# A change to a kernel

A Trainium2 kernel in Tile. Each change is traced through the code before it is run; then its result is given, and at the end why.

## The inputs

From the reference program:

~~~python
D_MODEL = 1024
BATCH = 1
SEQ = 1024
DEPTH = 1
CHUNK = 64
N_META = 16
BLOCK = math.gcd(N_META, CHUNK)
N_MIXERS = 2
N_LAYERS_A = (DEPTH + N_MIXERS - 1) // N_MIXERS
N_LAYERS_B = DEPTH // N_MIXERS
EPS = 1e-6
D_FF = 2816
A_HEADS = 8
A_DK = D_MODEL // 2 // A_HEADS
A_DV = D_MODEL // A_HEADS
A_CONV = 4
A_QK = A_HEADS * A_DK
A_V = A_HEADS * A_DV
A_COLS = 2 * A_QK + 2 * A_V + 2 * A_HEADS
B_HEADS = 8
B_DK = 128
B_DV = D_MODEL // B_HEADS
B_F = B_HEADS * B_DK
B_I = B_HEADS * B_DV
B_COLS = 2 * B_F + 2 * B_I
kernel_name = 'hybrid_mlstm_hgrn2_macaron_trunk'
_drawn_inputs = setup_inputs
def setup_inputs(seed: int = 0) -> dict:
    key = jax.random.key(seed)
    ks = jax.random.split(key, 16)
    f32 = jnp.float32
    x = jax.random.normal(ks[0], (BATCH, SEQ, D_MODEL), f32)
    meta_tokens = jax.random.normal(ks[1], (N_META, D_MODEL), f32)
    norm_gains = 1.0 + 0.1 * jax.random.normal(ks[2], (DEPTH, 6, D_MODEL), f32)
    ffn_w_in = jax.random.normal(ks[3], (DEPTH, 2, D_MODEL, 2 * D_FF), f32) * D_MODEL ** -0.5
    ffn_w_out = jax.random.normal(ks[4], (DEPTH, 2, D_FF, D_MODEL), f32) * D_FF ** -0.5
    a_w_in = jax.random.normal(ks[5], (N_LAYERS_A, D_MODEL, A_COLS), f32) * D_MODEL ** -0.5
    a_conv_w = jax.random.normal(ks[6], (N_LAYERS_A, A_CONV, 2 * A_QK), f32) * A_CONV ** -0.5
    a_conv_b = 0.01 * jax.random.normal(ks[7], (N_LAYERS_A, 2 * A_QK), f32)
    i_bias = 0.1 * jax.random.normal(ks[8], (N_LAYERS_A, A_HEADS), f32)
    f_bias_a = jnp.linspace(3.0, 6.0, A_HEADS, dtype=f32)[None, :] + 0.1 * jax.random.normal(ks[9], (N_LAYERS_A, A_HEADS), f32)
    a_gate_b = jnp.concatenate([i_bias, f_bias_a], axis=-1)
    a_w_out = jax.random.normal(ks[10], (N_LAYERS_A, A_V, D_MODEL), f32) * A_V ** -0.5
    b_w_in = jax.random.normal(ks[11], (N_LAYERS_B, D_MODEL, B_COLS), f32) * D_MODEL ** -0.5
    b_f_bias = 0.1 * jax.random.normal(ks[12], (N_LAYERS_B, B_F), f32)
    b_lb_raw = 0.5 * jax.random.normal(ks[13], (DEPTH, B_F), f32)
    b_g_norm = 1.0 + 0.1 * jax.random.normal(ks[14], (N_LAYERS_B, B_I), f32)
    b_w_out = jax.random.normal(ks[15], (N_LAYERS_B, B_I, D_MODEL), f32) * B_I ** -0.5
    return {'x': x, 'meta_tokens': meta_tokens, 'norm_gains': norm_gains, 'ffn_w_in': ffn_w_in,
            'ffn_w_out': ffn_w_out, 'a_w_in': a_w_in, 'a_conv_w': a_conv_w, 'a_conv_b': a_conv_b,
            'a_gate_b': a_gate_b, 'a_w_out': a_w_out, 'b_w_in': b_w_in, 'b_f_bias': b_f_bias,
            'b_lb_raw': b_lb_raw, 'b_g_norm': b_g_norm, 'b_w_out': b_w_out}
def setup_inputs(seed=0):
    import zlib
    import numpy as np
    out = dict(_drawn_inputs(seed))
    spreads = {}
    factors = {'a_conv_b': 3.946}
    for name, (base, spread) in spreads.items():
        noise = np.random.default_rng([zlib.crc32(name.encode()), seed]).standard_normal(out[name].shape)
        drawn = base * np.exp(spread * noise) if base else spread * noise
        out[name] = __import__('jax').numpy.asarray(drawn.astype(out[name].dtype))
    for name, factor in factors.items():
        out[name] = (out[name] * factor).astype(out[name].dtype)
    return out
~~~

## The kernel

This version passes the check below. Parts that the changes do not touch are left out, as marked.

~~~python
from collections import deque
from contextlib import ExitStack
import numpy as np
import concourse.bass as bass
import concourse.tile as tile
from concourse import mybir
from concourse._compat import with_exitstack
F32 = mybir.dt.float32
F32R = mybir.dt.float32r
BF16 = mybir.dt.bfloat16
I32 = mybir.dt.int32
AF = mybir.ActivationFunctionType
ALU = mybir.AluOpType
PSUM = bass.MemoryType.PSUM
DRAM = bass.MemoryType.DRAM
P = 128
KT = 8
D = 1024
NF = 22
NMETA = 16
T = 1040
HEADS = 8
# ... lines 23 to 28 stand in the diff
        self.i, self.n, self.meta, self.s0 = i, n, meta, s0
        self.subs = [(0, n)] if n <= 512 else [(0, n // 2), (n // 2, n - n // 2)]
    def part(self, s0, n):
        return Half(self.i, n, 0, self.s0 + s0)
@with_exitstack
def trunk(ctx: ExitStack, tc: tile.TileContext, xa, xb, w1, w2, wqk, wv, wog, wo, par, cst, out):
    nc = tc.nc
# ... lines 36 to 62 stand in the diff
    h2 = [dram.tile([P, KT, 512], F32, name=f"h2_{h.i}") for h in halves]
    vd = dram.tile([9, P, D], F32, name="vd")
# ... lines 65 to 84 stand in the diff
                    break
                except StopIteration:
                    tasks.popleft()
# ... lines 88 to 114 stand in the diff
        if done < n:
            w.append((done, n - done, n - 128))
        return w
    def rstd(src, n, scale, name, ret, fast=False, r=None, by_pool=0):
        acc = tmp(f"{name}_acc")
        for k in range(KT):
            if k == 0:
                act.square(acc[:, :n], src(k))
            else:
                sq = tmp(f"{name}_sq{k}")
                act.square(sq[:, :n], src(k))
                (vec if fast and k >= by_pool else pool).tensor_tensor(acc[:, :n], acc[:, :n], sq[:, :n], ALU.add)
# ... lines 127 to 133 left out
        ps = small.tile([P, 512], F32, name=f"{name}_ms", tag="ps")
        for j, (_, _, w0) in enumerate(win):
# ... lines 136 to 143 left out
        for _ in range(3):
# ... lines 145 to 149 left out
        for _ in range(1 if fast else 3):
# ... lines 151 to 153 left out
        for j in range(0, nw, 4):
            pb = small.tile([P, 512], F32, name=f"{name}_rb{j}", tag="ps")
            part = win[j : j + 4]
            for jj, (t0, m, w0) in enumerate(part):
                pe.matmul(
                    pb[:, jj * 128 : jj * 128 + m],
                    lhsT=y[:, j + jj : j + jj + 1].to_broadcast([P, P]),
                    rhs=ident[:, t0 - w0 : t0 - w0 + m],
                    start=True,
                    stop=True,
                )
            a, b = part[0][0], part[-1][0] + part[-1][1]
            act.copy(r[:, a:b], pb[:, : b - a])
        ret.append(r)
        yield
# ... lines 169 to 204 stand in the diff
        yield from rstd(lambda k: rs[:, k, b.s0 : e], n, scale, name, ret, fast)
        r = ret[0]
        for k in range(KT):
            y = rs[:, k, b.s0 : e]
            if fast:
                act.activation(y, y, AF.Copy, scale=gains[:, gi, k : k + 1])
        for k in (0, 1, 2, 3, 4, 7, 5, 6) if fast else range(KT):
            y = rs[:, k, b.s0 : e]
            if fast:
                (pool if k == 7 else vec).tensor_tensor(y, y, r[:, :n], ALU.mult)
            else:
                vec.scalar_tensor_tensor(y, y, gains[:, gi, k : k + 1], r[:, :n], ALU.mult, ALU.mult)
            (pool if not fast or k in (0, 2, 7) else vec).tensor_tensor(y, y, res(k), ALU.add)
            if not fast:
                queue.dma_start(out[b.i, :, k, b.s0 : e], y)
            elif k in (1, 3, 5, 6):
                j = k - k % 2
# ... lines 222 to 375 stand in the diff
            for c in range(0, n, 512):
                m = min(512, n - c)
                f = tmp(f"{name}_f")
                sp.dma_start(f[:p, :m], cst[:p, c0 + c : c0 + c + m])
                act.copy(t[:, c : c + m], f[:p, :m])
            return t
        idb = const("idb", 0, [P, P], BF16)
        mask = const("mask", 128, [P, P], BF16)
        selflat = const("sel", 256, [40, HEADS, P], F32R)
        sel = selflat.rearrange("p (h c) -> p h c", c=P)
        state = mc.tile([P, 4, 130], F32, name="state")
        halo = mc.tile([P, KT, 4], F32, name="halo")
        va = mc.tile([P, HEADS, 130], F32, name="va")
        pool.memset(va[:, :, 128:130], 1.0)
        mext = mc.tile([8, 530], F32, name="mext")
        mlast = mc.tile([8, 1], F32, name="mlast")
        pool.memset(mlast, 0.0)
        NM = mc.tile([40, 528], F32R, name="nm")
        WI = mc.tile([40, 512], F32R, name="wi")
        AE = mc.tile([40, 528], F32, name="ae")
        z40 = tmp("z40")
        pool.memset(z40[:40, :528], 0.0)
        act.copy(NM, z40[:40, :528])
        act.copy(WI, z40[:40, :512])
        pool.memset(AE, 0.0)
        pool.memset(halo, 0.0)
        def fm(h, name, every=2):
            w = next_w()
            ps = big.tile([P, 1024], F32, name=f"{name}_ps", tag="big")
            for k in range(KT):
                for pi, (wp_, xp_) in enumerate(PASSES):
# ... lines 407 to 413 stand in the diff
                        )
                if k % every == every - 1:
                    tick()
            return ps
        def psv(h, ps, p0=0, p1=P):
            if h.n > 512:
                return ps[p0:p1].rearrange("p (s c) -> p s c", s=2)[:, :, : h.n // 2]
# ... lines 421 to 423 left out
        def gates(h, gt, ps_of):
# ... lines 425 to 428 left out
            def part(j):
                return w[:, 40 * j : 40 * j + 8 * nc_].rearrange("p (c g) -> p c g", g=8)
# ... lines 431 to 469 left out
            prev = mext[:, o : o + 512].rearrange("p (c t) -> p c t", t=P)[:, :, 0:1].to_broadcast([8, 4, P])
# ... lines 471 to 476 left out
        def keys_queries(h):
            n = h.n
            for c in (4, 5, 6, 7, 0, 1, 2, 3):
# ... lines 480 to 484 left out
                ac = tmp("zacc")
                vec.tensor_scalar(
                    ac[:, :n], zc[:, 3 : 3 + n], convw[:, 3, c : c + 1], convb[:, c : c + 1], ALU.mult, ALU.add
                )
                for j in range(3):
                    vec.scalar_tensor_tensor(
                        ac[:, :n], zc[:, j : j + n], convw[:, j, c : c + 1], ac[:, :n], ALU.mult, ALU.add
                    )
                act.activation(R[h.i][:, c, :], ac[:, :n], AF.Silu)
        def values(h, parts):
# ... lines 495 to 501 stand in the diff
                    ps = small.tile([P, 512], F32, name="pv", tag="ps")
                    for k in range(KT):
                        for pi, (wp_, xp_) in enumerate(PASSES):
# ... lines 505 to 511 stand in the diff
                        if k % 4 == 3:
                            tick()
                    vt = tmp("vt")
                    act.copy(vt[:L, :VW], ps[:L, :VW])
                    sp.dma_start(vd[ci, :L, g * VW - 16 + v0 : (g + 1) * VW - 16], vt[:L, v0:VW])
                    if g == 0:
                        if not got:
                            gates_t = tmp("gates_t")
                            pool.memset(gates_t[:, :200], 0.0)
                        gt = gates_t[:, 40 * len(got) : 40 * len(got) + 40]
                        vec.tensor_copy(gt[:L, 0:8], vt[:L, 0:8])
                        vec.tensor_copy(gt[:L, 32:40], vt[:L, 8:16])
                        got.append((t0, L))
                if g == 0:
                    tasks.appendleft(gates(h, gates_t, got))
        def out_gates(h):
            n = h.n
            for c in range(KT):
                ps = fm(h, f"wog{h.i}_{c}")
                e = tmp("oge")
                act.activation(sbv(h, e[:, :n]), psv(h, ps), AF.Sigmoid)
                sp.dma_start(
                    ogd[4 * h.i : 4 * h.i + 4, :, c].rearrange("c p t -> p c t"),
                    e[:, h.meta : n].rearrange("p (c t) -> p c t", t=P),
                )
        def scan_chunk(h, c):
            meta = c < 0
            L = NMETA if meta else P
            t0 = 0 if meta else h.meta + c * P
            ci = 0 if meta else 1 + 4 * h.i + c
            qk = R[h.i]
            sp.dma_start(va[:L, :, 0:128], vd[ci, :L].rearrange("t (h v) -> t h v", h=HEADS))
            ps = small.tile([P, 512], F32, name="pat", tag="ps")
            pe.transpose(ps[:L, 0:40], AE[:, t0 : t0 + L], ident[:40, :40])
            at = mp.tile([P, 40], F32, name="at", tag="at")
            vec.tensor_copy(at[:L], ps[:L, 0:40])
            ps = small.tile([P, 512], F32, name="pkt", tag="ps")
            for j in range(4):
                pe.transpose(ps[:L, j * P : (j + 1) * P], qk[:, 4 + j, t0 : t0 + L], ident)
            kw = mp.tile([P, HEADS, DK], F32, name="kw", tag="kw", bufs=1)
            kwf = kw.rearrange("p h d -> p (h d)")
            act.copy(kwf[:L], ps[:L])
            yield
            if meta:
                pd = small.tile([P, 512], F32, name="pdm", tag="ps")
# ... lines 557 to 563 stand in the diff
                act.activation(wm[:L], wm[:L], AF.Exp)
                vec.tensor_tensor(kw[:L], kw[:L], wm[:L].unsqueeze(2).to_broadcast([L, HEADS, DK]), ALU.mult)
                yield
            else:
                o = c * P
                pw = small.tile([P, 512], F32, name="pw", tag="ps")
                for j in range(4):
# ... lines 571 to 573 left out
                qs = mp.tile([P, 4, P], F32, name="qs", tag="qs", bufs=1)
# ... lines 575 to 579 left out
                for g in range(2):
                    pd = small.tile([P, 512], F32, name="pdd", tag="ps")
# ... lines 582 to 604 left out
                for g, j0, G in ((0, 0, 3), (1, 0, 3), (0, 3, 1), (1, 3, 1)):
                    r0 = g * DK
                    pn = small.tile([P, 512], F32, name="pn", tag="ps")
                    hs = slice(2 * j0 + g, 2 * (j0 + G - 1) + g + 1, 2)
# ... lines 609 to 624 left out
            for j0 in (0, 3):
                pu = small.tile([P, 512], F32, name="pu_", tag="ps")
                js = range(j0, min(j0 + 3, 4))
                for j in js:
                    for e in range(2):
                        pe.matmul(pu[e * DK : (e + 1) * DK, (j - j0) * 129 : (j - j0 + 1) * 129],
                                  lhsT=kw[:L, 2 * j + e], rhs=va[:L, 2 * j + e, 0:129], start=True, stop=True)
                for j in js:
                    src = pu[:, (j - j0) * 129 : (j - j0 + 1) * 129]
                    if meta:
                        vec.tensor_copy(state[:, j, 0:129], src)
                    else:
                        vec.scalar_tensor_tensor(state[:, j, 0:129], state[:, j, 0:129], dec[:, j : j + 1], src,
                                                 ALU.mult, ALU.add)
            yield
            if meta:
                return
            og = wr.tile([P, KT, P], F32, name="og", tag="raw")
            sp.dma_start(og, ogd[4 * h.i + c])
            for g in range(2):
                py = small.tile([P, 512], F32, name="py", tag="ps")
                for hh in range(4):
                    pe.transpose(py[:, hh * P : (hh + 1) * P], yt[:, 4 * g + hh], ident)
                t = tmp("yo")
                tv = t[:, :512].rearrange("p (j t) -> p j t", j=4)
                vec.tensor_tensor(tv, py.rearrange("p (j t) -> p j t", j=4), og[:, 4 * g : 4 * g + 4], ALU.mult)
                split_to(xh[h.i][:, 0, 4 * g : 4 * g + 4, c * P : (c + 1) * P],
                         xh[h.i][:, 1, 4 * g : 4 * g + 4, c * P : (c + 1) * P], tv)
# ... lines 653 to 668 stand in the diff
        finish()
# ... lines 670 to 722 stand in the diff
    xt = x.reshape(T, KT, P).transpose(2, 1, 0)
    def tiles(w):
# ... lines 725 to 731 stand in the diff
    par = np.zeros((P, 104), np.float32)
    par[:, 0:48] = f["norm_gains"][0].reshape(6, KT, P).transpose(2, 0, 1).reshape(P, 48)
    par[:, 48:80] = f["a_conv_w"][0].reshape(4, KT, P).transpose(2, 0, 1).reshape(P, 32)
    par[:, 80:88] = f["a_conv_b"][0].reshape(KT, P).T
    par[:, 88:104] = f["a_gate_b"][0]
    cst = np.zeros((P, 1280 + 1056), np.float32)
    cst[:, 0:128] = np.eye(P)
    cst[:, 128:256] = np.where(np.arange(P)[:, None] <= np.arange(P)[None, :], 0.0, -1e30)
    for h in range(8):
        cst[[h, 32 + h], 256 + h * P : 256 + (h + 1) * P] = 1.0
    cst[0:8, 1280:] = 1.0
# ... lines 743 to 745 left out
        "xa": xt[:, :, :528], "xb": xt[:, :, 528:], "w1": w1, "w2": w2, "wqk": tiles(wa[:, 0:1024]), "wv": wv,
        "wog": tiles(wa[:, 2048:3072]), "wo": tiles(f["a_w_out"][0]), "par": par, "cst": cst,
    }
def kernel(**inputs):
# ... lines 750 to 753 left out
    args = [nc.dram_tensor(k, a.shape, mybir.dt.from_np(a.dtype), kind="ExternalInput").ap() for k, a in arrays.items()]
    args.append(nc.dram_tensor("out", (2, P, KT, 512), F32, kind="ExternalOutput").ap())
# ... lines 756 to 760 left out
~~~

## The check

Each version is built for the chip and then run in the instruction-level simulator with its race detector on. The run must end, and the outputs must be finite and agree with the reference within bounds. A version can fail by a data race, a semaphore race, a deadlock, NaN or inf, wrong values, a read of memory that it has not written, or a refusal by the build. The simulator fills memory that was never written with NaN and refuses most reads of bytes that still belong to an earlier tile. Tile gives a tile its slot at its first write; tiles of one tag take their slots in the order in which the code first writes them, while other ready work may be reordered; a deadlock over slots is found when the kernel is built. The race detector takes semaphore waits and drains, with what follows from them, as order. Queue order serves between TensorE's matmuls and transposes, except in the row-tile case below; on another engine it does not order a compute instruction's write after an earlier compute instruction's read, whatever the distance. It also counts as data races, when nothing orders them, two engines on one PSUM bank and 32-partition quadrant, reads included; two matmuls from different row tiles of one tiling mode into one bank and quadrant; and two Pool instructions in which different Q7 cores both read or both write the same 16 partitions, the cores being counted from each operand's start partition. A wait on an engine's compute instruction covers its earlier compute instructions. Most reads of SBUF or PSUM bytes last written under another tensor's name are refused, padding included.

## Change 1, to the kernel above

~~~diff
--- before.py
+++ after.py
@@ -23,6 +23,7 @@
 DK = 64
 EPS = 1e-6
 VW = 260
+SL = 520
 PASSES = ((0, 0), (0, 1), (1, 0))
 class Half:
     def __init__(self, i, n, meta=0, s0=0):
@@ -36,27 +37,28 @@
     vec, act, pool, pe, sp = nc.vector, nc.scalar, nc.gpsimd, nc.tensor, nc.sync
     cp = ctx.enter_context(tc.tile_pool(name="cp", bufs=1))
     slab = ctx.enter_context(tc.tile_pool(name="slab", bufs=1))
-    wr = ctx.enter_context(tc.tile_pool(name="wr", bufs=3))
-    ws = ctx.enter_context(tc.tile_pool(name="ws", bufs=4))
-    tp = ctx.enter_context(tc.tile_pool(name="tp", bufs=6))
+    wr = ctx.enter_context(tc.tile_pool(name="wr", bufs=4))
+    wc = ctx.enter_context(tc.tile_pool(name="wc", bufs=9))
+    tp = ctx.enter_context(tc.tile_pool(name="tp", bufs=8))
     st = ctx.enter_context(tc.tile_pool(name="st", bufs=2))
     big = ctx.enter_context(tc.tile_pool(name="big", bufs=2, space=PSUM))
     small = ctx.enter_context(tc.tile_pool(name="small", bufs=4, space=PSUM))
     dram = ctx.enter_context(tc.tile_pool(name="dram", bufs=1, space=DRAM))
+    def stage(name, side, bufs=1):
+        es = ExitStack()
+        return es, es.enter_context(tc.tile_pool(name=name, bufs=bufs, side=side, reuse_waits="tile"))
     A, B = Half(0, 528, NMETA), Half(1, 512, 0)
+    C, E = Half(0, 512), Half(1, 512)
     halves = [A, B]
-    hin = [xa, xb]
-    xh = [slab.tile([P, 2, KT, h.n], F32R, name=f"xh{h.i}") for h in halves]
     R = [slab.tile([P, KT, h.n], F32, name=f"r{h.i}") for h in halves]
-    def load_x(b, src, ks=range(0, KT, 2)):
-        for k in ks:
-            sp.dma_start(R[b.i][:, k : k + 2], src[:, k : k + 2])
+    xh = [None, None]
     pk = cp.tile([P, 104], F32, name="pk")
     gains = pk[:, 0:48].rearrange("p (i k) -> p i k", k=KT)
     convw = pk[:, 48:80].rearrange("p (j k) -> p j k", k=KT)
     convb = pk[:, 80:88]
     ident = cp.tile([P, P], F32, name="ident")
     ones = cp.tile([P, 1], F32, name="ones")
+    rn = [cp.tile([P, h.n], F32, name=f"rn{h.i}") for h in halves]
     vec.memset(ones, 1.0)
     act.activation(cp.tile([P, 1], F32, name="table"), ones, AF.Silu)
     h1 = [dram.tile([P, KT, 512], F32, name=f"h1_{h.i}") for h in halves]
@@ -65,20 +67,9 @@
     ogd = dram.tile([8, P, KT, P], F32, name="ogd")
     def tmp(name):
         return tp.tile([P, 532], F32, name=name, tag="tmp")
-    def load_w(src, name, wpool, rpool, pieces=1, **kw):
-        n = src.shape[-1]
-        raw = rpool.tile([P, 4 * VW], F32, name=f"{name}_raw", tag="raw")[:, :n]
-        w = wpool.tile([P, 2, n], F32R, name=name, tag="w", **kw)
-        for c in range(0, n, n // pieces):
-            c = slice(c, c + n // pieces)
-            sp.dma_start(raw[:, c], src[..., c])
-            act.copy(w[:, 0, c], raw[:, c])
-            vec.tensor_tensor(w[:, 1, c], raw[:, c], w[:, 0, c].bitcast(F32), ALU.subtract)
-        return w
     tasks = deque()
-    rate = [1]
     def tick(n=1):
-        for _ in range(n * rate[0]):
+        for _ in range(n):
             while tasks:
                 try:
                     next(tasks[0])
@@ -88,27 +79,106 @@
     def finish():
         while tasks:
             tick()
-    FB, F1, FT, FE = 16, 4, 16, 19
-    order = []
-    def ffn_order(li, first, joint, last):
-        return [(w1[li, f, :, j], f"w1_{li}_{f}_{j}") for f in (*first, *joint, *last) for j in range(2)]
+    def split_w(src, name):
+        n = src.shape[-1]
+        t = wc.tile([P, 2, SL], F32R, name=name, tag="w")
+        act.copy(t[:, 0, :n], src)
+        vec.tensor_tensor(t[:, 1, :n], src, t[:, 0, :n].bitcast(F32), ALU.subtract)
+        return t
+    def raw_w(src, name):
+        t = wr.tile([P, 2 * SL], F32, name=f"{name}_raw", tag="raw")[:, : src.shape[-1]]
+        sp.dma_start(t, src)
+        return t
+    class Plain:
+        raws = 1
+        def __init__(self, src, name):
+            self.src, self.name = src, name
+            n = src.shape[-1]
+            m = SL if n == 2 * SL else 512
+            self.cuts = [(c, min(c + m, n)) for c in range(0, n, m)]
+            self.slots = len(self.cuts)
+        def fetch(self):
+            self.raw = raw_w(self.src, self.name)
+        def prep(self):
+            return [split_w(self.raw[:, a:b], f"{self.name}_{a}") for a, b in self.cuts]
+        frees = 1
+    class Pair:
+        def __init__(self, li, f, tag, sums):
+            self.li, self.f, self.name, self.sums = li, f, f"w1{tag}_{li}_{f}", sums
+            self.s = None
+        def fetch(self):
+            self.g, self.u = (raw_w(w1[self.li, self.f, :, j], f"{self.name}_{j}") for j in range(2))
+        def part(self, i):
+            g, u = self.g, self.u
+            if i in (0, 1):
+                return g[:, 512 * i : 512 * i + 512]
+            if i == 3:
+                return u[:, 512:1024]
+            if self.s is None:
+                self.s = s = [self.sums.tile([P, 512], F32, name=f"{self.name}_s{j}", tag=f"s{j}") for j in range(4)]
+                pool.tensor_tensor(s[0], u[:, 0:512], u[:, 512:1024], ALU.add)
+                pool.tensor_tensor(s[1], s[0], g[:, 0:512], ALU.subtract)
+                pool.tensor_tensor(s[3], g[:, 512:1024], s[1], ALU.subtract)
+                pool.tensor_tensor(s[2], g[:, 0:512], u[:, 0:512], ALU.subtract)
+            return self.s[{4: 0, 5: 1, 6: 2, 2: 3}[i]]
+    class Product:
+        slots = 1
+        def __init__(self, pair, i):
+            self.pair, self.i = pair, i
+            self.raws = 2 if i == 0 else 0
+            self.frees = 2 if i == 3 else 0
+        def fetch(self):
+            if self.i == 0:
+                self.pair.fetch()
+        def prep(self):
+            return [split_w(self.pair.part(self.i), f"{self.pair.name}_p{self.i}")]
+    AHEAD = 8
+    order, fetched, ready = deque(), deque(), deque()
+    held, limit = [0, 0], [4]
+    def fetch():
+        while order and held[0] + order[0].raws <= limit[0]:
+            e = order.popleft()
+            e.fetch()
+            held[0] += e.raws
+            fetched.append(e)
+    def next_w():
+        while True:
+            fetch()
+            if not fetched or (ready and held[1] + fetched[0].slots > AHEAD):
+                break
+            e = fetched.popleft()
+            ready.append((e.prep(), e.slots))
+            held[0] -= e.frees
+            held[1] += e.slots
+        w, n = ready.popleft()
+        held[1] -= n
+        return w
+    def first_phase_order(li, fs, tag, sums):
+        prev = None
+        for f in fs:
+            pair = Pair(li, f, tag, sums)
+            order.extend(Product(pair, i) for i in (0, 1, 4))
+            if prev:
+                order.append(Product(prev, 3))
+            order.extend(Product(pair, i) for i in (5, 2, 6))
+            prev = pair
+        order.append(Product(prev, 3))
+    def second_phase_order(li, fs, tag):
+        c = slice(fs[0] * P, (fs[-1] + 1) * P)
+        order.extend(Plain(w2[li, d, :, c], f"w2{tag}_{li}_{fs[0]}_{d}") for d in range(KT))
+    GROUPS = [range(0, 6), range(6, 12), range(12, 17), range(17, 22)]
+    def ffn_order(li, tag, sums, again=False):
+        for g in GROUPS:
+            first_phase_order(li, g, tag, sums)
+            second_phase_order(li, g, tag)
+        if again:
+            second_phase_order(li, GROUPS[-1], f"{tag}x")
     def qkv_order(i):
-        return [(wqk[c], f"wqk{i}_{c}") for c in (4, 5, 6, 7, 0, 1, 2, 3)]
+        order.extend(Plain(wqk[c], f"wqk{i}_{c}") for c in (4, 5, 6, 7, 0, 1, 2, 3))
     def v_order(i, parts):
-        return [(wv[g, j], f"wv{i}_{g}_{j}") for g in parts for j in range(2)]
+        order.extend(Plain(wv[g, j], f"wv{i}_{g}_{j}") for g in parts for j in range(2))
     def sq_order(w, nm):
-        return [(w[c], f"{nm}_{c}") for c in range(KT)]
-    order += ffn_order(0, [*range(F1), *range(F1)], range(F1, FT), [*range(FT, NF), *range(FT, NF)])
-    order += v_order(0, range(4)) + qkv_order(0) + sq_order(wog, "wog0")
-    order += qkv_order(1) + v_order(1, (1, 2)) + sq_order(wo, "wo0") + v_order(1, (0, 3)) + sq_order(wog, "wog1")
-    order += ffn_order(1, [*range(FB), *range(FB)], range(FB, FT), [*range(FT, NF), *range(FT, NF), *range(FE, NF)])
-    loaded = deque()
-    ahead = [0]
-    def next_w(pieces=1):
-        while order and len(loaded) < 1 + ahead[0]:
-            src, name = order.pop(0)
-            loaded.append(load_w(src, name, ws, wr, pieces))
-        return loaded.popleft()
+        order.extend(Plain(w[c], f"{nm}_{c}") for c in range(KT))
     def windows(n):
         w = [(t, 128, t) for t in range(0, n - 127, 128)]
         done = len(w) * 128
@@ -169,36 +239,59 @@
     def split_to(dst_hi, dst_lo, src):
         act.copy(dst_hi, src)
         vec.tensor_tensor(dst_lo, src, dst_hi.bitcast(F32), ALU.subtract)
-    def pre_norm(b, gi, name, fast=False):
-        ret = []
-        n, e = b.n, b.s0 + b.n
-        yield from rstd(lambda k: R[b.i][:, k, b.s0 : e], n, 1.0, name, ret, fast)
-        r = ret[0]
+    def split_x(b, gi, dst, name):
+        n, r = b.n, rn[b.i]
         for k in range(KT):
             t = tmp(f"{name}_x{k}")
-            vec.scalar_tensor_tensor(
-                t[:, :n], R[b.i][:, k, b.s0 : e], gains[:, gi, k : k + 1], r[:, :n], ALU.mult, ALU.mult
-            )
-            split_to(xh[b.i][:, 0, k, b.s0 : e], xh[b.i][:, 1, k, b.s0 : e], t[:, :n])
-            yield
-    def post_norm(b, gi, scale, res, name):
+            vec.scalar_tensor_tensor(t[:, :n], R[b.i][:, k, :n], gains[:, gi, k : k + 1], r[:, :n], ALU.mult, ALU.mult)
+            split_to(dst[:, 0, k, :n], dst[:, 1, k, :n], t[:, :n])
+            yield
+    def combine_x(b, gi, dst, name, fast=False):
+        n, r, m = b.n, rn[b.i], b.n // 2
+        eng = vec if fast else pool
+        for k in range(4):
+            q = []
+            for j in (k, k + 4):
+                t = tmp(f"{name}_x{j}")
+                vec.scalar_tensor_tensor(
+                    t[:, :n], R[b.i][:, j, :n], gains[:, gi, j : j + 1], r[:, :n], ALU.mult, ALU.mult)
+                q.append(t)
+            (b11, b12), (b21, b22) = ((t[:, :m], t[:, m:n]) for t in q)
+            ta, tb = tmp(f"{name}_ta{k}"), tmp(f"{name}_tb{k}")
+            t1, t2, t3, t4 = ta[:, :m], ta[:, m:n], tb[:, :m], tb[:, m:n]
+            eng.tensor_tensor(t1, b12, b11, ALU.subtract)
+            eng.tensor_tensor(t2, b22, t1, ALU.subtract)
+            pool.tensor_tensor(t3, b22, b12, ALU.subtract)
+            pool.tensor_tensor(t4, b21, t2, ALU.subtract)
+            def put(s, c, src):
+                o = dst[:, :, k, s : s + c, :m]
+                v = src.rearrange("p (s t) -> p s t", s=c)
+                split_to(o[:, 0], o[:, 1], v)
+            put(0, 1, b11)
+            put(1, 2, q[1][:, :n])
+            yield
+            put(3, 2, ta[:, :n])
+            yield
+            put(5, 2, tb[:, :n])
+            yield
+    def post_norm(b, gi, scale, res, name, fast=False):
         rs, n = R[b.i], b.n
         ret = []
-        yield from rstd(lambda k: rs[:, k, :n], n, scale, name, ret)
+        yield from rstd(lambda k: rs[:, k, :n], n, scale, name, ret, fast)
         r = ret[0]
         for k in range(KT):
             h0 = tmp(f"{name}_h{k}")
             sp.dma_start(h0[:, :n], res[:, k, :n])
             t = tmp(f"{name}_t{k}")
             vec.scalar_tensor_tensor(t[:, :n], rs[:, k, :n], gains[:, gi, k : k + 1], r[:, :n], ALU.mult, ALU.mult)
-            pool.tensor_tensor(rs[:, k, :n], t[:, :n], h0[:, :n], ALU.add)
-            yield
-    def chain(b, gi, scale, res, spill, name):
-        yield from post_norm(b, gi, scale, res, name)
+            (vec if fast and k % 2 else pool).tensor_tensor(rs[:, k, :n], t[:, :n], h0[:, :n], ALU.add)
+            yield
+    def chain(b, gi, scale, res, spill, name, fast=False):
+        yield from post_norm(b, gi, scale, res, name, fast)
         m = min(b.n, 512)
         for k in range(0, KT, 2):
             sp.dma_start(spill[b.i][:, k : k + 2], R[b.i][:, k : k + 2, b.n - m : b.n])
-        yield from pre_norm(b, gi + 1, f"{name}p")
+        yield from rstd(lambda k: R[b.i][:, k, : b.n], b.n, 1.0, f"{name}p", [], fast, rn[b.i])
     def last_norm(b, gi, scale, res, name, fast, queue=None):
         rs, n, e = R[b.i], b.n, b.s0 + b.n
         ret = []
@@ -222,154 +315,132 @@
                 (act if k % 4 == 1 else sp).dma_start(
                     out[b.i, :, j : j + 2, b.s0 : e], rs[:, j : j + 2, b.s0 : e])
             yield
-    class Ffn:
-        def __init__(self, li):
-            self.li = li
-            self.w2 = 2
-            self.pend = None
-            self.seen = [set(), set()]
-            self.scale = {}
-        def weights(self, f, tag):
-            return [next_w(), next_w(), (f, tag)]
-        @staticmethod
-        def shaped(t, n):
-            return t[:, :n].rearrange("p (s c) -> p s c", s=2) if n > 512 else t[:, :n]
-        def unit(self, w, b):
-            self.gate(w, b, self.products(w, b))
-        def products(self, w, b, both=False):
-            n, subs = b.n, b.subs
-            x = xh[b.i]
-            if n > 512:
-                pg = big.tile([P, 1024], F32, name="pg", tag="big")
-                pu = big.tile([P, 1024], F32, name="pu", tag="big")
-                bank = [[q[:, s * 512 : s * 512 + m] for s, (_, m) in enumerate(subs)] for q in (pg, pu)]
-                m = subs[0][1]
-                view = [q.rearrange("p (s c) -> p s c", s=2)[:, :, :m] for q in (pg, pu)]
-            else:
-                pg = big.tile([P, 1024], F32, name="pgu", tag="big")
-                bank = [[pg[:, :n]], [pg[:, 512 : 512 + n]]]
-                view = [pg[:, :n], pg[:, 512 : 512 + n]]
-            for i in range(2 * KT):
-                j, k = (i // 2 % 2, i // 4 * 2 + i % 2) if both else divmod(i, KT)
+    def first_phase(b, fs, X, keep):
+        m = b.n // 2
+        n = b.n
+        done = []
+        def product(dst, x, first):
+            w = next_w()[0]
+            for k in range(4):
                 for pi, (wp_, xp_) in enumerate(PASSES):
-                    for s, (s0, m) in enumerate(subs):
+                    pe.matmul(
+                        dst,
+                        lhsT=w[:, wp_, k * P : (k + 1) * P],
+                        rhs=X[:, xp_, k, x, :m],
+                        start=(first and k == 0 and pi == 0),
+                        stop=(k == 3 and pi == 2),
+                        skip_group_check=True,
+                    )
+                if k % 2:
+                    tick()
+        def close(f, a, g, u):
+            product(a, 6, False)
+            vec.tensor_tensor(g[:, :m], g[:, :m], a, ALU.mult)
+            vec.tensor_tensor(g[:, m:n], g[:, m:n], u[:, m:n], ALU.mult)
+            ac = keep.tile([P, 2, n], F32R, name=f"ac{b.i}_{f}", tag="ac")
+            split_to(ac[:, 0], ac[:, 1], g[:, :n])
+            done.append(ac)
+        prev = None
+        for f in fs:
+            q = big.tile([P, 1024], F32, name="pgu", tag="big")
+            a, c = q[:, :m], q[:, 512 : 512 + m]
+            p2 = small.tile([P, 512], F32, name="pp2", tag="ps")[:, :m]
+            t, u, g = tmp("p15"), tmp("u2"), tmp("sg")
+            product(a, 0, True)
+            act.copy(t[:, :m], a)
+            product(p2, 1, True)
+            product(c, 3, True)
+            act.copy(t[:, m:n], c)
+            vec.tensor_tensor(g[:, :m], t[:, :m], p2, ALU.add)
+            if prev:
+                close(*prev)
+            product(a, 4, False)
+            act.copy(u[:, :m], a)
+            product(c, 2, False)
+            vec.tensor_tensor(g[:, m:n], u[:, :m], c, ALU.add)
+            act.activation(g[:, :n], g[:, :n], AF.Silu)
+            product(a, 5, False)
+            vec.tensor_tensor(u[:, m:n], t[:, m:n], a, ALU.add)
+            prev = (f, a, g, u)
+        close(*prev)
+        return done
+    def second_phase(b, acs, first, each=None):
+        for d in range(KT):
+            w = next_w()
+            ps = [small.tile([P, 512], F32, name="pd", tag="ps")[:, :m] for _, m in b.subs]
+            for i, a in enumerate(acs):
+                for pi, (wp_, xp_) in enumerate(PASSES):
+                    for q, (s0, m) in zip(ps, b.subs):
                         pe.matmul(
-                            bank[j][s],
-                            lhsT=w[j][:, wp_, k * P : (k + 1) * P],
-                            rhs=x[:, xp_, k, b.s0 + s0 : b.s0 + s0 + m],
-                            start=(k == 0 and pi == 0),
-                            stop=(k == KT - 1 and pi == 2),
+                            q,
+                            lhsT=w[i // 4][:, wp_, i % 4 * P : (i % 4 + 1) * P],
+                            rhs=a[:, xp_, b.s0 + s0 : b.s0 + s0 + m],
+                            start=(i == 0 and pi == 0),
+                            stop=(i == len(acs) - 1 and pi == 2),
                         )
                 if i % 2:
                     tick()
-            return view
-        def gate(self, w, b, view):
-            n = b.n
-            sg = tmp("sg")
-            s = self.shaped(sg, n)
-            r = self.scale.get(b.i)
-            if r is None:
-                act.activation(s, view[0], AF.Silu)
-                vec.tensor_tensor(s, s, view[1], ALU.mult)
-            else:
-                vec.tensor_tensor(s, view[0], self.shaped(r, n), ALU.mult)
-                act.activation(sg[:, :n], sg[:, :n], AF.Silu)
-                vec.tensor_tensor(s, s, view[1], ALU.mult)
-                vec.tensor_tensor(sg[:, :n], sg[:, :n], r[:, :n], ALU.mult)
-            a = self.fp.tile([P, 2, n], F32R, name="ac", tag=f"ac{b.i}")
-            split_to(a[:, 0], a[:, 1], sg[:, :n])
-            if isinstance(w[2], tuple):
-                f, tag = w[2]
-                w[2] = load_w(w2[self.li, f], f"w2_{self.li}_{tag}_{f}", self.fp, wr, bufs=self.w2)
-            self.down()
-            self.pend = (b, a, w[2])
-        def down(self, each=None):
-            if self.pend is None:
-                return
-            b, a, w = self.pend
-            self.pend = None
-            first = b.s0 not in self.seen[b.i]
-            self.seen[b.i] |= set(range(b.s0, b.s0 + b.n))
-            for d in range(KT):
-                for s0, m in b.subs:
-                    ps = small.tile([P, 512], F32, name="pd", tag="ps")
-                    for pi, (wp_, xp_) in enumerate(PASSES):
-                        pe.matmul(
-                            ps[:, :m],
-                            lhsT=w[:, wp_, d * P : (d + 1) * P],
-                            rhs=a[:, xp_, s0 : s0 + m],
-                            start=(pi == 0),
-                            stop=(pi == 2),
-                        )
-                    dst = R[b.i][:, d, b.s0 + s0 : b.s0 + s0 + m]
-                    if first:
-                        vec.tensor_copy(dst, ps[:, :m])
-                    else:
-                        vec.tensor_tensor(dst, dst, ps[:, :m], ALU.add)
-                if each is not None:
-                    next(each)
-        def run(self, fs, hs, tag):
-            for f in fs:
-                w = self.weights(f, tag)
-                for h in hs:
-                    self.unit(w, h)
-    ffa = Ffn(0)
-    with tc.tile_pool(name="fpa", bufs=2) as fp:
-        ffa.fp = fp
-        sp.dma_start(pk, par)
-        load_x(A, xa, (0,))
-        w0 = [next_w(2), next_w()]
-        load_x(A, xa, (2, 4, 6))
-        sp.dma_start(ident, cst[:, 0:128])
-        for k in range(KT):
-            x, g = R[0][:, k], gains[:, 0, k : k + 1]
-            act.activation(xh[0][:, 0, k], x, AF.Copy, scale=g)
-            vec.scalar_tensor_tensor(xh[0][:, 1, k], x, g, xh[0][:, 0, k].bitcast(F32), ALU.mult, ALU.subtract)
-        rA = fp.tile([P, 528], F32, name="rA", bufs=1)
-        rt = []
-        tasks.append(rstd(lambda k: R[0][:, k], A.n, 1.0, "n00", rt, True, rA, 4))
-        ffa.scale[0] = rA
-        ahead[0] = 2
-        rate[0] = 3
-        w1_ = ffa.weights(1, "a")
-        load_x(B, xb)
-        held = []
-        for q in ffa.products(w0, A, True):
-            c = tmp("held")
-            act.copy(ffa.shaped(c, A.n), q)
-            held.append(ffa.shaped(c, A.n))
-        q = ffa.products(w1_, A)
+            for q, (s0, m) in zip(ps, b.subs):
+                dst = R[b.i][:, d, b.s0 + s0 : b.s0 + s0 + m]
+                if first:
+                    vec.tensor_copy(dst, q)
+                else:
+                    vec.tensor_tensor(dst, dst, q, ALU.add)
+            if each is not None:
+                next(each)
+    def run_groups(b, X, keep, before_last):
+        for i, fs in enumerate(GROUPS):
+            acs = first_phase(b, fs, X, keep)
+            if i == len(GROUPS) - 1:
+                before_last()
+            second_phase(b, acs, i == 0)
+    def x_tile(p, n):
+        return p.tile([P, 2, 4, 7, n // 2], F32R, name="x7")
+    es_x, px = stage("px0", "left")
+    es_f, pf = stage("pf0", "right")
+    es_k, pa = stage("pa0", "right", 7)
+    X = x_tile(px, A.n)
+    sp.dma_start(pk, par)
+    for k in range(0, KT, 2):
+        sp.dma_start(R[0][:, k : k + 2], xa[:, k : k + 2])
+    sp.dma_start(ident, cst[:, 0:128])
+    ffn_order(0, "a", pf)
+    fetch()
+    ffn_order(0, "b", pf)
+    order_b = None
+    for _ in rstd(lambda k: R[0][:, k], A.n, 1.0, "n00", [], True, rn[0], 2):
+        pass
+    for k in range(0, KT, 2):
+        sp.dma_start(R[1][:, k : k + 2], xb[:, k : k + 2])
+    for _ in combine_x(A, 0, X, "n00", True):
+        pass
+    tasks.append(rstd(lambda k: R[1][:, k], B.n, 1.0, "n01", [], False, rn[1]))
+    run_groups(A, X, pa, lambda: tasks.append(combine_x(B, 0, X, "n01")))
+    finish()
+    tasks.append(chain(A, 1, 0.5, xa, h1, "ca0"))
+    mixer = {}
+    def to_mixer():
         finish()
-        rate[0] = 1
-        ffa.gate([*w0, (0, "a")], A, held)
-        ffa.gate(w1_, A, q)
-        tasks.append(pre_norm(B, 0, "n0_1"))
-        ffa.run(range(2, F1), [A], "a")
-        finish()
-        def scale_x():
-            for k in range(KT):
-                hi, lo = xh[0][:, 0, k], xh[0][:, 1, k]
-                t = tmp(f"xs{k}")
-                pool.tensor_tensor(t[:, : A.n], hi.bitcast(F32), lo.bitcast(F32), ALU.add)
-                vec.tensor_tensor(t[:, : A.n], t[:, : A.n], rA, ALU.mult)
-                split_to(hi, lo, t[:, : A.n])
-                yield
-                yield
-        tasks.append(scale_x())
-        ffa.run(range(F1), [B], "b")
-        finish()
-        ffa.scale.clear()
-        ffa.run(range(F1, FT), [A, B], "j")
-        ffa.run(range(FT, NF), [A], "a")
-        ffa.down()
-        tasks.append(chain(A, 1, 0.5, xa, h1, "ca0"))
-        ffa.run(range(FT, NF), [B], "b")
-        ffa.down()
-        finish()
-    tasks.append(chain(B, 1, 0.5, xb, h1, "ca1"))
-    with ExitStack() as mx:
-        mc = mx.enter_context(tc.tile_pool(name="mc", bufs=1))
-        mp = mx.enter_context(tc.tile_pool(name="mp", bufs=2))
+        es_x.close()
+        mixer["xa"] = stage("pxa", "left")
+        xh[0] = mixer["xa"][1].tile([P, 2, KT, A.n], F32R, name="xh0")
+        tasks.append(split_x(A, 2, xh[0], "ca0"))
+    v_order(0, range(4)), qkv_order(0), sq_order(wog, "wog0")
+    qkv_order(1), v_order(1, range(4)), sq_order(wog, "wog1")
+    sq_order(wo, "wo0"), sq_order(wo, "wo1")
+    run_groups(B, X, pa, to_mixer)
+    finish()
+    es_k.close()
+    es_f.close()
+    es_b, pxb = stage("pxb", "right")
+    xh[1] = pxb.tile([P, 2, KT, B.n], F32R, name="xh1")
+    def chain_b():
+        yield from chain(B, 1, 0.5, xb, h1, "ca1")
+        yield from split_x(B, 2, xh[1], "ca1")
+    tasks.append(chain_b())
+    es_mc, mc = stage("mc", "left")
+    es_mp, mp = stage("mp", "left", 2)
+    if True:
         def const(name, c0, shape, dt):
             p, n = shape[0], int(np.prod(shape[1:]))
             t = mc.tile([p, n], dt, name=name)
@@ -407,7 +478,7 @@
                     for s, (s0, m) in enumerate(h.subs):
                         pe.matmul(
                             ps[:, s * 512 : s * 512 + m],
-                            lhsT=w[:, wp_, k * P : (k + 1) * P],
+                            lhsT=w[k // 4][:, wp_, k % 4 * P : (k % 4 + 1) * P],
                             rhs=xh[h.i][:, xp_, k, s0 : s0 + m],
                             start=(k == 0 and pi == 0),
                             stop=(k == KT - 1 and pi == 2),
@@ -495,7 +566,7 @@
             toks = ([(0, 0, NMETA)] if h.meta else []) + [
                 (1 + 4 * h.i + c, h.meta + c * P, P) for c in range(4)]
             for g in parts:
-                w = [next_w(), next_w()]
+                w = next_w() + next_w()
                 got = []
                 v0 = 16 if g == 0 else 0
                 for ci, t0, L in toks:
@@ -505,7 +576,7 @@
                             pe.matmul(
                                 ps[:L, :VW],
                                 lhsT=xh[h.i][:, xp_, k, t0 : t0 + L],
-                                rhs=w[k // 4][:, wp_, (k % 4) * VW : (k % 4 + 1) * VW],
+                                rhs=w[k // 2][:, wp_, k % 2 * VW : (k % 2 + 1) * VW],
                                 start=(k == 0 and pi == 0),
                                 stop=(k == KT - 1 and pi == 2),
                             )
@@ -557,7 +628,7 @@
                 for h8 in range(HEADS):
                     pe.matmul(pd[:L, 2 * h8 : 2 * h8 + 2], lhsT=sel[:, h8, :L], rhs=NM[:, L - 2 : L],
                               start=True, stop=True)
-                wm = mp.tile([P, HEADS], F32, name="wm", tag="wm")
+                wm = mp.tile([P, HEADS], F32, name="wm", tag="wm", bufs=1)
                 vec.tensor_tensor(
                     wm[:L].unsqueeze(2), pd[:L, 0:16].rearrange("p (h two) -> p h two", two=2)[:, :, 1:2],
                     at[:L, 0:8].unsqueeze(2), ALU.add)
@@ -653,16 +724,17 @@
                 yield
         def mixer_out(h):
             for d in range(KT):
-                w = next_w() if h.i == 0 else load_w(wo[d], f"wo{h.i}_{d}", ws, wr)
+                w = next_w()
                 ps = big.tile([P, 1024], F32, name="po", tag="big")
                 for k in range(KT):
                     for pi, (wp_, xp_) in enumerate(PASSES):
-                        pe.matmul(ps[:, :512], lhsT=w[:, wp_, k * P : (k + 1) * P],
+                        pe.matmul(ps[:, :512], lhsT=w[k // 4][:, wp_, k % 4 * P : (k % 4 + 1) * P],
                                   rhs=xh[h.i][:, xp_, k, 0:512],
                                   start=(k == 0 and pi == 0), stop=(k == KT - 1 and pi == 2))
                     if k % 2:
-                        yield
+                        tick()
                 vec.tensor_copy(R[h.i][:, d, :512], ps[:, :512])
+        limit[0] = 3
         values(A, range(4))
         keys_queries(A)
         out_gates(A)
@@ -670,53 +742,62 @@
         for c in range(-1, 4):
             tasks.append(scan_chunk(A, c))
         keys_queries(B)
-        values(B, (1, 2))
+        values(B, range(4))
         finish()
-        for _ in mixer_out(A):
-            pass
-        tasks.append(chain(Half(0, 512), 3, 1.0, h1[0], h2, "cm0"))
-        values(B, (0, 3))
+        for c in range(4):
+            tasks.append(scan_chunk(B, c))
         out_gates(B)
+        mixer_out(A)
         finish()
-        ffb = Ffn(1)
-        C, E = Half(0, 512), Half(1, 512)
-        with tc.tile_pool(name="fpb", bufs=2) as fp:
-            ffb.fp = fp
-            ffb.w2 = 1
-            for c in range(4):
-                tasks.append(scan_chunk(B, c))
-            tasks.append(mixer_out(B))
-            tasks.append(chain(E, 3, 1.0, h1[1], h2, "cm1"))
-            ffb.run(range(FB), [C], "a")
-            ffb.down()
-            finish()
-    with tc.tile_pool(name="fpc", bufs=2) as fp:
-        ffb.fp = fp
-        ffb.w2 = 2
-        ffb.run(range(FB), [E], "b")
-        ffb.run(range(FB, FT), [C, E], "j")
-        ffb.run(range(FT, NF), [C], "a")
-        ffb.down()
-        def resid(k):
-            t = tmp(f"cb0_h{k}")
-            sp.dma_start(t[:, :512], h2[0][:, k])
-            return t[:, :512]
-        tasks.append(last_norm(C, 5, 0.5, resid, "cb0", False, pool))
-        ffb.run(range(FT, FE), [E], "b")
+    es_mp.close()
+    es_mc.close()
+    mixer["xa"][0].close()
+    es_x, px = stage("px1", "left")
+    X = x_tile(px, C.n)
+    def chain_c():
+        yield from chain(C, 3, 1.0, h1[0], h2, "cm0", True)
+        yield from combine_x(C, 4, X, "cm0", True)
+    tasks.append(chain_c())
+    es_f, pf = stage("pf1", "left")
+    ffn_order(1, "a", pf)
+    ffn_order(1, "b", pf, True)
+    mixer_out(B)
+    finish()
+    es_b.close()
+    limit[0] = 4
+    es_k, pa = stage("pa1", "right", 7)
+    tasks.append(chain(E, 3, 1.0, h1[1], h2, "cm1"))
+    def to_e():
         finish()
+        tasks.append(combine_x(E, 4, X, "cm1"))
+    run_groups(C, X, pa, to_e)
+    finish()
+    def resid(k):
+        t = tmp(f"cb0_h{k}")
+        sp.dma_start(t[:, :512], h2[0][:, k])
+        return t[:, :512]
+    def end_c():
+        yield from last_norm(C, 5, 0.5, resid, "cb0", False, pool)
         for k in range(0, KT, 2):
             pool.dma_start(R[0][:, k : k + 2, :512], h2[1][:, k : k + 2])
-        E0, E1 = E.part(0, 256), E.part(256, 256)
-        ends = [last_norm(q, 5, 0.5, lambda k, q=q: R[0][:, k, q.s0 : q.s0 + 256], f"cb1{q.s0}", q is E1, sp)
-                for q in (E0, E1)]
-        ffb.run(range(FE, NF), [E0], "c")
-        ffb.down()
-        tasks.append(ends[0])
-        ffb.run(range(FE, NF), [E1], "d")
-        finish()
-        ffb.down(ends[1])
-        for _ in ends[1]:
-            pass
+    tasks.append(end_c())
+    E0, E1 = E.part(0, 256), E.part(256, 256)
+    ends = [last_norm(q, 5, 0.5, lambda k, q=q: R[0][:, k, q.s0 : q.s0 + 256], f"cb1{q.s0}", q is E1, sp)
+            for q in (E0, E1)]
+    for i, fs in enumerate(GROUPS):
+        acs = first_phase(E, fs, X, pa)
+        if i < len(GROUPS) - 1:
+            second_phase(E, acs, i == 0)
+    finish()
+    second_phase(E0, acs, False)
+    tasks.append(ends[0])
+    second_phase(E1, acs, False, ends[1])
+    finish()
+    for _ in ends[1]:
+        pass
+    es_k.close()
+    es_f.close()
+    es_x.close()
 def _layout(inputs):
     f = {k: np.asarray(inputs[k]) for k in inputs}
     x = np.concatenate([f["meta_tokens"], f["x"][0]], 0)
@@ -725,7 +806,7 @@
         c = w.shape[1] // P
         return w.reshape(KT, P, c, P).transpose(2, 1, 0, 3).reshape(c, P, KT * P)
     w1 = f["ffn_w_in"][0].reshape(2, KT, P, 2, NF, P).transpose(0, 4, 2, 3, 1, 5).reshape(2, NF, P, 2, D)
-    w2 = f["ffn_w_out"][0].reshape(2, NF, P, D)
+    w2 = f["ffn_w_out"][0].reshape(2, NF, P, KT, P).transpose(0, 3, 2, 1, 4).reshape(2, KT, P, NF * P)
     wa = f["a_w_in"][0]
     wv = np.concatenate([wa[:, 3072:3088], wa[:, 1024:2048]], 1)
     wv = wv.reshape(2, 4, P, 4, VW).transpose(3, 0, 2, 1, 4).reshape(4, 2, P, 4 * VW)
~~~

### Trace

1. The diff, hunk by hunk.
 - Constant `SL = 520`. Pools: `wr` 4 slots, `wc` 9, `tp` 8, plus a `stage` helper with left and right sides. `xh` starts empty; `rn` tiles are added.
 - `load_w` and the order lists give way to `raw_w`, `split_w`, `Plain`, `Pair`, `Product`, `fetch` and `next_w`.
 - `pre_norm` becomes `split_x` and `combine_x`; `chain` now leaves its norm in `rn`.
 - `Ffn` becomes `first_phase` (seven products per f, PSUM tags `big` and `ps`) and `second_phase` over four groups.
 - The mixer changes weight indexing, `wm` slots, `mixer_out`, and the order of `values`, `out_gates` and scan tasks.
 - The tail uses stages `px1`, `pf1`, `pa1`; `w2` gets a new host layout.

2. Do the seven products give gate and up? With g=(A11,A12) and u=(A21,A22), the sums are s0=A21+A22, s1=s0-A11, s3=A12-s1, s2=A11-A21. X slots 0..6 hold B11, B21, B22, T1=B12-B11, T2=B22-T1, T3=B22-B12, T4=B21-T2. Weights come in the order 0,1,4,(previous 3),5,2,6. The calls use x=0,1,3,(6),4,2,5. The pairs are A11·B11, A12·B21, S1·T1, A22·T4, S2·T2, S4·B22, S3·T3. Then g first half is P1+P2 and g second half is P1+P6+P5+P3. The u second half is P5+P1+P6+P7, and `a` ends as P1+P6+P7+A22·T4. These are the four Winograd blocks, so the algebra holds.

3. Does a `start` wipe another running sum? `a` is columns 0:264 and `c` begins at 512 of a two-bank tile, so each has its own bank; `p2` is a separate one-bank tile. The Trainium skill's page on PSUM says a first matmul clears the written bits of its whole 2 KiB bank. `product(c, 3, True)` therefore leaves `a` alone, and `product(a, 4, False)` adds. Reads of `a` between products are synchronised reads of a partial sum, which that page allows. No vector instruction takes two PSUM tensors: `t` and `u` are SBUF copies. Closed.

4. Weight shapes. For `w2[li, d, :, c]` the width is 768 or 640, cut at 512; `w[i // 4]` with `i % 4` covers i=0..5. For `wv`, width 1040 gives cuts of 520, two k each; `next_w() + next_w()` gives four tiles and `w[k // 2]` fits k=0..7. The host transpose (0,3,2,1,4) gives [layer, d, row, f, column], which matches the use.

5. Raw slots. A pair holds 2 and the next pair 2 more, reaching limit 4; the older pair's Product 3 frees 2 before a third pair is fetched. With `limit[0] = 3`, one slot is left for `og` in tag `raw`. In `mixer_out(B)` the second layer-1 pair cannot be fetched at limit 3, yet the first pair's six products suffice until the limit returns to 4. No empty pop results.

6. Split slots. In `values`, two popped tiles may be live beside eight ready ones, ten against nine slots. Is that a cycle? The tenth tile's write waits for matmuls that need only the first four tiles, and other ready work may go ahead. No wait leads back to the tenth tile, so it stalls without a deadlock.

7. At `px1` with `xh1` still open: 57344+8192+32768 plus 109664 is 207968 plus `st`, against about 212992. The tiles of `st` are left out, so the remaining bytes, about 4,900, cannot be fully accounted for. No overflow is shown. The side stacks close in LIFO order.

8. Buffer lifetimes in the first layer. `combine_x(B, 0, X, ...)` is queued after A's last `first_phase`, so X's readers are already traced; `finish()` precedes B. `to_mixer` finishes tasks before `es_x.close()`. `second_phase(..., first)` overwrites R only after the combine of that half. Closed.

9. The mixer's new order reads:
 `for c in range(4): tasks.append(scan_chunk(B, c))`, then `out_gates(B)`, `mixer_out(A)`, `finish()`.
 Before the change `out_gates(B)` and a `finish()` came ahead of the B scans. Does a scan need what `out_gates(B)` produces? It does: `sp.dma_start(og, ogd[4 * h.i + c])` reads ogd[4] for chunk 0, all eight k. Those bytes are written by `ogd[4 * h.i : 4 * h.i + 4, :, c]` once per c, for c=0..7, inside `out_gates(B)`. Calling `out_gates(A)` earlier fills only ogd[0:4]. No other printed line writes ogd[4:8].

10. Can the scan reach that read early? `out_gates` calls `fm` with `every=2`, whose `tick()` runs at k=1,3,5,7: four steps per c, 32 in all. The `finish()` before leaves the queue holding only the B scans. `tick()` advances `tasks[0]` by one yield.
 - c=0: ticks 1..4 run before the first store to ogd.
 - c=3: ticks 13..16 run with only k=0..2 of ogd stored.
 - c=7: ticks 29..32 run before k=7 is stored.
 Even the 32nd tick comes before the last store, because `fm` returns first.

11. How many yields precede the `og` read? The printed ones are one after `act.copy(kwf[:L], ps[:L])` and one after the `pu` loops. The rest lie in left-out lines, among them a body run twice and a body run four times. One or two per body trip gives about 8 to 14 in all. Exceeding 32 would need many yields in each trip. The exact number is not printed, so this rests on an estimate, with a wide margin.

12. Could the dependency tracking repair it? The read of ogd[4] is traced before the stores of the later k, so they are a write after a read. The tracker keeps the read first, and the read takes bytes that no instruction wrote. With about 10 yields, chunk 0 reads ogd[4] when k=0 and k=1 are present and k=2..7 are not.

13. A second effect of the same order: chunk 0 ends with `split_to(xh[h.i][:, 0, ...])` on columns 0:128 of xh[1]. The later `fm` calls of `out_gates(B)` read `xh[h.i][:, xp_, k, s0 : s0 + m]` for all 512 columns. The remaining gates would be computed from scan output instead of normalised input, giving wrong values as well. For A neither hazard exists: `out_gates(A)` and `finish()` precede its scans.

14. The tail: `end_c` loads h2[1] into R[0] after the C output, and `finish()` precedes E0. The last group's weights are ordered twice for E0 and E1. Nothing wrong is seen there.

15. Weighing: the early read of ogd[4] is met first, ahead of the overwritten xh[1], and holds on any schedule once the chunk gets there within 32 ticks. The unwritten bytes enter `vec.tensor_tensor(tv, ..., og[...], ALU.mult)`, so NaN would follow if the read itself were let through. The forecast is a read of never-written memory, with NaN as the near alternative; only an unusually large hidden yield count would save it.

Verdict before the run: it reads memory that it has not written, or goes out of bounds (chance of passing: 10 in 100).

### Result

The version produced NaN or inf.

~~~text
NonfiniteError: ogd_96 has 98304 nan elements, 75%
~~~

## Trying a fix

Steps 9, 10 and 12 found it: 98304 elements, 75% of `ogd[4]`, are k=2..7 of eight. `out_gates(B)` must precede the scans; `mixer_out(A)` still overlaps them. `values(B, range(4))` puts `gates` left of A scans likely unfinished, sharing `AE`, `NM`, `WI`; as a caution `finish()` is put ahead of it.

~~~diff
--- before.py
+++ after.py
@@ -743,9 +743,10 @@
             tasks.append(scan_chunk(A, c))
         keys_queries(B)
+        finish()
         values(B, range(4))
         finish()
+        out_gates(B)
         for c in range(4):
             tasks.append(scan_chunk(B, c))
-        out_gates(B)
         mixer_out(A)
         finish()
~~~

All of `ogd[4:8]` is stored, and `xh[1]` read by the gates, before a B scan is traced. A's scans end before `gates` of B rewrites their tiles. The weight order stays `wv1`, `wog1`, `wo0`, and no tile or slot is added. A later fault hidden by the NaN, in the second layer or the tail, is the main risk; a new slot order at build is a smaller one. Chance of passing: 81 in 100.

The patched version passed the check.

The run confirms the main move: `out_gates(B)` now stores `ogd[4:8]` before B's scans are queued, which cures the fault (not run on a chip). It gives up the interleaving of `out_gates(B)` with those scans in the traced code, keeping that of `mixer_out(A)`. The added `finish()` before `values(B, range(4))` also ends the interleaving of that call with A's scans in the traced code. "likely unfinished" and the sharing guessed at left-out lines, so the need for that line is not shown.

## Why change 1 failed

The deciding rule is Tile's: it takes dependencies in the traced order, so a store traced after a read cannot supply it. That memory never written is filled with NaN is the check's rule.

In the kernel before the change the same `og` read was protected by `out_gates(B)` and `finish()` ahead of the scan tasks.

A chip would be harmed: the program itself loads the gates before storing them, so stale DRAM would scale the output (not run).

The trace in hindsight. The cause was right: the forecast named a read of memory not written, and NaN came, which step 15 gave as the near alternative. Steps 9, 10 and 12 decided it.

Step 11 rested on left-out lines and estimated 8 to 14 yields. The result narrows this to 8 to 11 before the `og` read, and confirms step 12's "k=0 and k=1 are present". The doubt in step 15 about "an unusually large hidden yield count" is settled.

The second fault, step 13's overwrite of xh[1] under later `fm` reads, was not shown by a run of its own. The patched version closes it by the same move, since every gate product of B is traced before its scans begin.

To carry over. When a change moves a producer call that ticks a task queue, check whether the tasks already queued read what that call has still to store, and count ticks against yields up to the read.
